# A change to a kernel

A Trainium2 kernel in raw Bass. Each change is traced through the code before it is run; then its result is given, and at the end why.

## The inputs

From the reference program:

~~~python
D_MODEL = 1024
BATCH = 1
SEQ = 1024
DEPTH = 2
DEC_BATCH = 8
DEC_SEQ = 1
PAST_LEN = 256
PAGE_SIZE = 128
MLSTM_HEADS = 4
MLSTM_DV = D_MODEL // 2 // MLSTM_HEADS
MLSTM_DK = MLSTM_DV // 2
MLSTM_CHUNK = 128
FOX_HEADS = 8
FOX_DH = D_MODEL // 2 // FOX_HEADS
Q_BLOCK = 128
RWKV_DH = 64
RWKV_HEADS = D_MODEL // RWKV_DH
RWKV_DECAY_RANK = 64
RWKV_A_RANK = 64
RWKV_G_RANK = 128
FFN_HIDDEN = -(-8 * D_MODEL // (3 * 256)) * 256
EPS = 1e-6
GN_EPS = 64e-5
IN_SIZES = (MLSTM_HEADS * MLSTM_DK, MLSTM_HEADS * MLSTM_DK, MLSTM_HEADS * MLSTM_DV, MLSTM_HEADS * MLSTM_DV,
            MLSTM_HEADS, MLSTM_HEADS, FOX_HEADS * FOX_DH, FOX_HEADS * FOX_DH, FOX_HEADS * FOX_DH, FOX_HEADS)
IN_COLS = sum(IN_SIZES)
MIX_WIDTH = MLSTM_HEADS * MLSTM_DV + FOX_HEADS * FOX_DH
kernel_name = 'mlstm_fox_rwkv7_hybrid_step'
~~~

The reference program's inputs, by name, type and shape:

~~~text
x_prompt: float32 [1, 1024, 1024]
x_sample: float32 [8, 1, 1024]
cache_fox_k: float32 [1, 20, 128, 8, 64]
cache_fox_v: float32 [1, 20, 128, 8, 64]
cache_fox_lf: float32 [1, 20, 128, 8]
state_mlstm_c: float32 [1, 8, 4, 64, 128]
state_mlstm_n: float32 [1, 8, 4, 64]
state_mlstm_m: float32 [1, 8, 4]
state_rwkv_s: float32 [1, 8, 16, 64, 64]
state_rwkv_shift: float32 [1, 8, 1024]
page_table: int32 [8, 2]
norm_g: float32 [2, 4, 1024]
hyb_w_in: float32 [1, 1024, 3088]
mlstm_i_bias: float32 [1, 4]
mlstm_f_bias: float32 [1, 4]
mlstm_out_g: float32 [1, 512]
fox_f_bias: float32 [1, 8]
hyb_w_out: float32 [1, 1024, 1024]
rwkv_mix: float32 [1, 6, 1024]
rwkv_w_r: float32 [1, 1024, 1024]
rwkv_w_k: float32 [1, 1024, 1024]
rwkv_w_v: float32 [1, 1024, 1024]
rwkv_w_o: float32 [1, 1024, 1024]
rwkv_w0: float32 [1, 1024]
rwkv_w1: float32 [1, 1024, 64]
rwkv_w2: float32 [1, 64, 1024]
rwkv_a0: float32 [1, 1024]
rwkv_a1: float32 [1, 1024, 64]
rwkv_a2: float32 [1, 64, 1024]
rwkv_g1: float32 [1, 1024, 128]
rwkv_g2: float32 [1, 128, 1024]
rwkv_k_k: float32 [1, 1024]
rwkv_k_a: float32 [1, 1024]
rwkv_r_k: float32 [1, 16, 64]
rwkv_ln_w: float32 [1, 1024]
rwkv_ln_b: float32 [1, 1024]
ffn_w_gate: float32 [2, 1024, 2816]
ffn_w_up: float32 [2, 1024, 2816]
ffn_w_down: float32 [2, 2816, 1024]
~~~

## The kernel

This version passes the check below. Parts that the changes do not touch are left out, as marked.

~~~python
import math
from contextlib import ExitStack
import numpy as np
import concourse.bass as bass
from concourse import mybir
F32 = mybir.dt.float32
F32R = mybir.dt.float32r
I32 = mybir.dt.int32
ALU = mybir.AluOpType
ACT = mybir.ActivationFunctionType
AX = mybir.AxisListType
P = 128
# ... lines 13 to 15 left out
T = TP + NS
KT = D // P
NCH = 3
CH = T // NCH
NT = TP // P
# ... lines 21 to 32 left out
START = 1
LN2 = math.log(2.0)
class Steps:
# ... lines 36 to 41 left out
    def chain(self, eng, ins, name, n=None):
        ins.then_inc(self.sem, 1)
        eng.wait_ge(self.sem, (self[name] if n is None else self.of(name, n)) + START)
# ... lines 45 to 57 left out
def decoder_step(nc, io):
    with ExitStack() as ctx:
# ... lines 60 to 71 left out
        def start(eng, part):
            for s in sems[part::5]:
                eng.sem_inc(s, START)
# ... lines 75 to 77 left out
        ones = sb("ones", [P, P])
        xT = sb("xT", [P, KT, T])
# ... lines 80 to 108 left out
        ROW = T * 4
# ... lines 110 to 114 left out
        sq = at("s", "sq", [P, 2, T], 0)
        hf = at("s", "hf", [P, 2, T], 0)
        acc = at("s", "acc", [P, T], 2 * ROW)
        sg = at("s", "sg", [P, T], 2 * ROW)
        rstd = at("s", "rstd", [P, T], 3 * ROW)
        lnv = at("s", "lnv", [P, T], 4 * ROW)
        stage = at("s", "stage", [P, 2, T], 3 * ROW)
        PS = ctx.enter_context(nc.psum_tensor("PS", [P, 8, 512], F32))
        def chunks(ap):
            return ap.rearrange("p (c n) -> p c n", c=NCH)
        def banks(u):
            return PS[:, 3 * u:3 * u + 3, 0:CH]
# ... lines 127 to 132 left out
        psum_free = [sem("psum_free0"), sem("psum_free1")]
        act_ready = sem("act_ready")
        hf_ready, hi_ready = sem("hf_ready"), sem("hi_ready")
        sq_ready, sq_used, ss_ready, ln_ready, rstd_ready = (
            sem(s) for s in ("sq_ready", "sq_used", "ss_ready", "ln_ready", "rstd_ready"))
        x_ready = sem("x_ready")
# ... lines 139 to 146 left out
        plan = {}
        def step(name, n0, n1):
            plan[name] = tuple(used)
# ... lines 150 to 165 left out
        def setup_gpsimd(pool):
            pool.memset(w_raw[:, :, :, :], 0.0).then_inc(setup_done, 1)
            pool.memset(ident[:, :], 0.0).then_inc(setup_done, 1)
            pool.memset(ones[:, :], 1.0).then_inc(setup_done, 1)
# ... lines 170 to 177 left out
        vec_loaded, vec_full = sem("vec_loaded"), sem("vec_full")
        x_loaded = [sem("x_loaded0"), sem("x_loaded1")]
        xt_full, xt_free = [sem("xt_full0"), sem("xt_full1")], [sem("xt_free0"), sem("xt_free1")]
        def load_x_sync(sp):
            xp = io["x_prompt"][0].rearrange("(t p) d -> p t d", p=P)
            for half in range(2):
                sp.dma_start(x_in[:, 4 * half:4 * half + 4, :], xp[:, 4 * half:4 * half + 4, :]).then_inc(x_loaded[half], 16)
            sp.dma_start(xs_in[:, :], io["x_sample"][:, 0, :]).then_inc(x_loaded[1], 16)
            for name, shape in (("norm_g", "l i (k p) -> (l i k) p"), ("rwkv_mix", "o i (k p) -> (o i k) p"),
                                ("rwkv_w0", ""), ("rwkv_a0", ""), ("rwkv_k_k", ""), ("rwkv_k_a", ""),
                                ("rwkv_r_k", "o (k h) d -> (o k) (h d)"), ("rwkv_ln_w", ""), ("rwkv_ln_b", ""),
                                ("mlstm_out_g", "")):
                src = io[name].rearrange(shape or "o (k p) -> (o k) p", **({"h": 2} if "h d" in shape else {"p": P}))
                c, n = VEC[name], src.shape[0]
                sp.dma_start(vec_in[c % P:c % P + n, c // P, :], src).then_inc(vec_loaded, 16)
        def load_x_tensor(pe):
            pe.wait_ge(setup_done, 8 + START)
            pe.wait_ge(vec_loaded, 160 + START)
            nc.tensor.transpose(PS[:, 2, 0:P], vec_in[:, 0, :], ident[:, :])
            nc.tensor.transpose(PS[:, 2, P:172], vec_in[0:44, 1, :], ident[0:44, 0:44]).then_inc(vec_full, 1)
            for t in range(NT):
                pe.wait_ge(x_loaded[t // 4], (16 if t < 4 else 32) + START)
                for half in range(2):
                    if t >= 1:
                        pe.wait_ge(xt_free[half], t + START)
                    for k in range(4):
                        mm = nc.tensor.transpose(PS[:, half, P * k:P * k + P],
                                                 x_in[:, t, P * (4 * half + k):P * (4 * half + k) + P], ident[:, :])
                    mm.then_inc(xt_full[half], 1)
            pe.wait_ge(xt_free[0], NT + START)
            for k in range(KT):
                mm = nc.tensor.transpose(PS[:, 0, NS * k:NS * k + NS], xs_in[:, P * k:P * k + P], ident[0:NS, 0:NS])
            mm.then_inc(xt_full[0], 1)
        def x_copy(eng_copy, half, t):
            src = PS[:, half, :].rearrange("p (k n) -> p k n", k=4)
            return eng_copy(xT[:, 4 * half:4 * half + 4, P * t:P * t + P], src)
        def load_x_scalar(act):
            for t in range(NT):
                act.wait_ge(xt_full[0], t + 1 + START)
                x_copy(nc.scalar.copy, 0, t).then_inc(xt_free[0], 1)
            act.wait_ge(xt_full[0], NT + 1 + START)
            nc.scalar.copy(xT[:, :, TP:T], PS[:, 0, 0:KT * NS].rearrange("p (k n) -> p k n", k=KT)).then_inc(xt_free[0], 1)
        def load_x_vector(dve):
            dve.wait_ge(vec_full, 1 + START)
            nc.vector.tensor_copy(vecs[:, :], PS[:, 2, 0:172]).then_inc(gain_in, 1)
            for t in range(NT):
                dve.wait_ge(xt_full[1], t + 1 + START)
                x_copy(nc.vector.tensor_copy, 1, t).then_inc(xt_free[1], 1)
        SUMMED_ON_TENSOR = (2, 4, 6)
        def sum_ready(eng, n):
            if n in SUMMED_ON_TENSOR:
                eng.wait_ge(sq_used, KT * (n + 1) + START)
# ... lines 230 to 237 stand in the diff
                nc.scalar.activation(sq[:, k % 2, :], src[:, k, :], ACT.Square).then_inc(sq_ready, 1)
            if n == 0:
                act.wait_ge(gain_in, 1 + START)
            sum_ready(act, n)
            nc.scalar.activation(chunks(lnv[:, :]), banks(0), ACT.Ln, bias=EPS_C, scale=1.0 / D).then_inc(ln_ready, 1)
            act.wait_ge(ln_ready, n + 1 + START)
            nc.scalar.activation(rstd[:, :], lnv[:, :], ACT.Exp, scale=-0.5).then_inc(rstd_ready, 1)
        def stats_vector(dve, n):
            for k in range(KT):
                g = KT * n + k
                dve.wait_ge(sq_ready, g + 1 + START)
                if k == 0:
                    nc.vector.tensor_copy(acc[:, :], sq[:, k % 2, :]).then_inc(sq_used, 1)
                else:
                    dve.wait_ge(sq_used, g + START)
                    nc.vector.tensor_tensor(acc[:, :], acc[:, :], sq[:, k % 2, :], ALU.add).then_inc(sq_used, 1)
        def stats_tensor(pe, n):
            if n in SUMMED_ON_TENSOR:
                pe.wait_ge(ln_ready, n + START)
                for k in range(KT):
                    pe.wait_ge(sq_ready, KT * n + k + 1 + START)
                    for c in range(NCH):
                        mm = nc.tensor.matmul(PS[:, c, 0:CH], ones[:, :], sq[:, k % 2, CH * c:CH * c + CH], start=(k == 0), stop=(k == KT - 1))
                    mm.then_inc(sq_used, 1)
                return
            pe.wait_ge(sq_used, KT * (n + 1) + START)
            for c in range(NCH):
                mm = nc.tensor.matmul(PS[:, c, 0:CH], ones[:, :], acc[:, CH * c:CH * c + CH], start=True, stop=True)
            mm.then_inc(ss_ready, 1)
        def split_vector(dve, r, make):
            for k in range(KT + 1):
                if k < KT:
                    if k >= 2:
                        dve.wait_ge(act_ready, KT * r + k - 1 + START)
                    make(k).then_inc(hf_ready, 1)
                if k >= 1:
                    dve.wait_ge(hf_ready, KT * r + k + START)
                    dve.wait_ge(hi_ready, KT * r + k + START)
                    nc.vector.tensor_tensor(act_lo[:, k - 1, :], hf[:, (k - 1) % 2, :],
                                            act_hi[:, k - 1, :].bitcast(F32), ALU.subtract).then_inc(act_ready, 1)
        def split_scalar(act, r):
            for k in range(KT):
                act.wait_ge(hf_ready, KT * r + k + 1 + START)
                nc.scalar.copy(act_hi[:, k, :], hf[:, k % 2, :]).then_inc(hi_ready, 1)
        def normed(dve, n):
            dve.wait_ge(rstd_ready, n + 1 + START)
            dve.wait_ge(gain_in, 1 + START)
            return lambda k: nc.vector.scalar_tensor_tensor(hf[:, k % 2, :], xT[:, k, :], gains[:, n, k:k + 1],
                                                            rstd[:, :], ALU.mult, ALU.mult)
        add_t = sem("add_t")
        def add_normed_vector(dve, n, m):
            dve.wait_ge(rstd_ready, n + 1 + START)
            for k in range(KT + 1):
                if k < KT:
                    if k >= 2:
                        dve.wait_ge(x_ready, KT * m + k - 1 + START)
                    nc.vector.scalar_tensor_tensor(hf[:, k % 2, :], oT[:, k, :], gains[:, n, k:k + 1], rstd[:, :],
                                                   ALU.mult, ALU.mult).then_inc(add_t, 1)
                if k >= 1:
                    dve.wait_ge(add_t, KT * m + k + START)
                    nc.vector.tensor_tensor(xT[:, k - 1, :], xT[:, k - 1, :], hf[:, (k - 1) % 2, :],
                                            ALU.add).then_inc(x_ready, 1)
        def load_w(sp, u, k, src, dst=None):
            sp.wait_ge(w_split[u], k + START)
            sp.dma_start(w_raw[:, u, 0:src.shape[1], :] if dst is None else dst, src).then_inc(w_loaded[u], 16)
        def split_w(pool, u, k, kts, hi_count):
            pool.wait_ge(w_loaded[u], 16 * (k + 1) + START)
            pool.wait_ge(psum_full[u], k + START)
            pool.sem_inc(w_turn, 1)
            nc.gpsimd.tensor_copy(w_hi[:, u, 0:kts, :], w_raw[:, u, 0:kts, :]).then_inc(w_hi_done, 1)
            pool.wait_ge(w_hi_done, hi_count + START)
            nc.gpsimd.tensor_tensor(w_lo[:, u, 0:kts, :], w_raw[:, u, 0:kts, :],
                                    w_hi[:, u, 0:kts, :].bitcast(F32), ALU.subtract).then_inc(w_split[u], 1)
        def split_pairs(pool, name, pairs, kts, k_off=0):
            k0, k1 = plan[name][0] + k_off, plan[name][1] + k_off
            with pool.Fori(0, pairs) as i:
                split_w(pool, 0, k0 + i, kts, k0 + k1 + 2 * i + 1)
                split_w(pool, 1, k1 + i, kts, k0 + k1 + 2 * i + 2)
        def tile_products(pe, u, k, hi, lo, kts, ready, ready_base):
            pe.wait_ge(w_split[u], k + 1 + START)
            pe.wait_ge(psum_free[u], k + START)
            for kt in range(kts):
                pe.wait_ge(ready, ready_base + kt + 1 + START)
                for part, (w, x) in enumerate(((w_hi, hi), (w_hi, lo), (w_lo, hi))):
                    for c in range(NCH):
                        mm = nc.tensor.matmul(PS[:, 3 * u + c, 0:CH], w[:, u, kt, :], x[:, kt, CH * c:CH * c + CH],
                                              start=(kt == 0 and part == 0), stop=(kt == kts - 1 and part == 2))
            mm.then_inc(psum_full[u], 1)
        def gemm_tensor(pe, name, pairs, r, k_off=0):
            k0, k1 = plan[name][0] + k_off, plan[name][1] + k_off
# ... lines 328 to 330 left out
        def load_pairs(sp, name, pairs, w, c0=0, k_off=0):
            k0, k1 = plan[name][0] + k_off, plan[name][1] + k_off
# ... lines 333 to 335 left out
        def store_scalar(act, name, pairs, dst, row0, s0, func=ACT.Copy, k_off=0):
            k0, k1 = plan[name][0] + k_off, plan[name][1] + k_off
            with act.Fori(0, pairs) as i:
                for u, k in ((0, k0), (1, k1)):
                    act.wait_ge(psum_full[u], k + i + 1 + START)
                    act.wait_ge(stored[u], (i + s0) * 16 + START)
                    nc.scalar.activation(chunks(stage[:, u, :]), banks(u), func).then_inc(psum_free[u], 1)
                    act.wait_ge(psum_free[u], k + i + 1 + START)
                    act.dma_start(dst[bass.ds(i * (2 * P) + (row0 + P * u), P), :], stage[:, u, :]).then_inc(stored[u], 16)
        def keep_scalar(act, name):
            k0, k1 = plan[name]
            with act.Fori(0, KT // 2) as i:
                for u, k in ((0, k0), (1, k1)):
                    act.wait_ge(psum_full[u], k + i + 1 + START)
                    nc.scalar.copy(oT[:, bass.ds(2 * i + u, 1), :].rearrange("p o (c n) -> p (o c) n", c=NCH), banks(u)).then_inc(psum_free[u], 1)
# ... lines 351 to 353 left out
        def ffn_groups(eng, body):
            with eng.Fori(0, HGROUPS) as g:
                body(g, HG)
            body(HGROUPS, HREST)
        def ffn_sync(sp, l):
            name = f"ffn{l}"
            k0, k1 = plan[name]
# ... lines 361 to 369 left out
        def ffn_gpsimd(pool, l):
            k0, k1 = plan[f"ffn{l}"]
# ... lines 372 to 377 left out
        def ffn_tensor(pe, l, r):
            k0, k1 = plan[f"ffn{l}"]
# ... lines 380 to 387 left out
        def ffn_scalar(act, l):
            k0, k1 = plan[f"ffn{l}"]
            h0 = l * HT
            def body(g, n):
                with act.Fori(0, n) as i:
                    act.wait_ge(psum_full[0], g * 8 + (i + (k0 + 1)) + START)
                    act.wait_ge(hid_ready, g * HG + (i + h0) + START)
                    nc.scalar.activation(chunks(sg[:, :]), banks(0), ACT.Silu).then_inc(psum_free[0], 1)
                    act.wait_ge(psum_free[1], g * 8 + (i + (k1 + 1)) + START)
                    nc.scalar.copy(hid_hi[:, bass.ds(i, 1), :], hf[:, 0:1, :]).then_inc(hid_hi_ready, 1)
            ffn_groups(act, body)
        def ffn_vector(dve, l, m):
            k0, k1 = plan[f"ffn{l}"]
# ... lines 401 to 404 left out
            def body(g, n):
                with dve.Fori(0, n) as i:
                    dve.wait_ge(psum_free[0], g * 8 + (i + (k0 + 1)) + START)
                    dve.wait_ge(psum_full[1], g * 8 + (i + (k1 + 1)) + START)
                    nc.vector.tensor_tensor(chunks(hf[:, 0, :]), banks(1), chunks(sg[:, :]), ALU.mult).then_inc(psum_free[1], 1)
# ... lines 410 to 412 left out
                with dve.Fori(0, KT // 2) as i:
                    for u, k in ((0, k0), (1, k1)):
                        dve.wait_ge(psum_full[u], g * 8 + (i + (k + n + 1)) + START)
                        tile = oT[:, bass.ds(2 * i + u, 1), :].rearrange("p o (c n) -> p (o c) n", c=NCH)
                        nc.vector.tensor_tensor(tile, banks(u), tile, ALU.add).then_inc(psum_free[u], 1)
# ... lines 418 to 422 left out
        g_ig, g_lf, g_ff, g_t0, g_t1, g_b, g_M, g_wi = (
            at("h", n, [FH, T], i * ROW) for i, n in enumerate(("g_ig", "g_lf", "g_ff", "g_t0", "g_t1", "g_b", "g_M", "g_wi")))
# ... lines 425 to 480 left out
        def gates_scalar(act):
# ... lines 482 to 484 left out
            GA.chain(act, nc.scalar.activation(row(g_ig[0:MH, :]), PS[0:MH, 0:3, 0:CH], ACT.Identity, bias=bias_i[:, :]), "ig")
            GA.chain(act, nc.scalar.copy(row(g_t0[0:MH, :]), PS[32:32 + MH, 0:3, 0:CH]), "mf")
            nc.scalar.copy(row(g_ff[:, :]), PS[64:64 + FH, 0:3, 0:CH]).then_inc(psum_free[0], 1)
            act.wait_ge(psum_free[0], 1 + START)
# ... lines 489 to 539 left out
        def proj_stored(eng, *tiles):
            for u in range(2):
                last = [t for t in tiles if t % 2 == u]
                if last:
                    eng.wait_ge(stored[u], 16 * (max(last) // 2 + 1) + START)
# ... lines 545 to 558 left out
        ml_den, ml_r, ml_r2, ml_ss, ml_t, ml_ln, ml_rs, ml_fac, ml_abs = (
            at("s", n, [P, NT], 10912 + 32 * i) for i, n in enumerate("ml_den ml_r ml_r2 ml_ss ml_t ml_ln ml_rs ml_fac ml_abs".split()))
# ... lines 561 to 563 left out
        ON_SCALAR = {0: "va0", 1: "va1", 3: "e", 11: "num0", 12: "num1", 13: "num2", 14: "sq abs", 16: "ln rs"}
# ... lines 565 to 573 left out
        def ml_free(eng, name):
            r = MT.names.index(name)
            if r >= 2:
# ... lines 577 to 579 left out
                eng.wait_ge(owner.sem, owner[kept] + START)
            else:
                eng.wait_ge(cols_done, 3 + START)
# ... lines 583 to 635 left out
        def hybrid_tensor(pe):
# ... lines 637 to 654 left out
            def keys_values(n, j):
# ... lines 656 to 658 left out
                for i, c in enumerate(range(*C_GROUPS[j])):
                    ins = mm(PS[0:DK, ml_bank(f"C{j}.{n}"), AV * i:AV * i + AV], ml_kw[:, c, :], ml_va[:, c, 0:AV], start=True, stop=True)
                ins.then_inc(MT.sem, 1)
            def numerators(n, j):
# ... lines 663 to 665 left out
                for i, c in enumerate(range(*C_GROUPS[j])):
# ... lines 667 to 676 left out
            for t in range(GT):
                u, k, _, _ = gate_tile(t)
                pe.wait_ge(w_split[u], k + 1 + START)
                pe.wait_ge(psum_free[u], k + START)
                for kt in range(KT):
                    for part, (w, x) in enumerate(((w_hi, act_hi), (w_hi, act_lo), (w_lo, act_hi))):
                        for c in range(NCH):
                            ins = mm(PS[:, 3 * u + c, 0:CH], w[:, u, kt, :], x[:, kt, CH * c:CH * c + CH],
# ... lines 685 to 703 left out
        def hybrid_scalar(act):
            for g in range(SLOTS):
# ... lines 706 to 708 left out
                for n, s in heads_at(g):
# ... lines 710 to 730 left out
                    if s == 14:
                        act.wait_ge(MA.sem, MA[f"num2.{n}"] + START)
                        nc.scalar.activation(ml_sq[:, :, :], ml_num[:, :, 0:DV], ACT.Square).then_inc(MA.sem, 1)
# ... lines 734 to 741 left out
                if g % KT == KT - 1:
# ... lines 743 to 745 left out
                    nc.scalar.activation(chunks(stage[:, u, :]), banks(u), ACT.Sigmoid if 8 <= t < 12 else ACT.Copy).then_inc(psum_free[u], 1)
                    act.wait_ge(psum_free[u], k + 1 + START)
                    act.dma_start(proj[row:row + P, :], stage[:, u, :]).then_inc(stored[u], 16)
        def hybrid_vector(dve):
# ... lines 750 to 753 left out
            for g in range(SLOTS):
                for n, s in heads_at(g):
# ... lines 756 to 765 left out
                    if s in (7, 8, 9):
# ... lines 767 to 770 left out
                        for i, c in enumerate(range(*C_GROUPS[j])):
# ... lines 772 to 798 left out
        fx_in_q, fx_in_k, fx_in_v = ([at("h", f"fx_{n}0", [P, TP], 3 * ROW + 4096 * i), at("hl", f"fx_{n}1", [P, TP], 4096 * i)]
                                     for i, n in enumerate("qkv"))
# ... lines 801 to 809 left out
        fx_part, fx_min, fx_sum, fx_inv = (at("h", f"fx_{n}", [P, FSTEPS, 2], 256 * i) for i, n in enumerate("part min sum inv".split()))
# ... lines 811 to 855 left out
        def ring_free(eng, name):
            r = ring.index(name)
            if r >= 2:
                owner = FV if ring[r - 2] in FV.names else FA
                eng.wait_ge(owner.sem, owner[ring[r - 2]] + START)
        def fox_sync(sp):
            sp.wait_ge(ml_stored, 16 * MH + START)
            for p in range(FP + 2):
                x = p % 2
                if p < FP:
                    proj_stored(sp, 12 + 3 * p, 13 + 3 * p, 14 + 3 * p)
                    if p == 1:
                        sp.wait_ge(psum_full[1], plan["out0"][1] + START)
# ... lines 869 to 878 left out
        def fox_gpsimd(pool):
            for p in range(FP):
# ... lines 881 to 884 left out
                if p == 1:
                    pool.wait_ge(psum_full[1], plan["out0"][1] + START)
# ... lines 887 to 893 left out
        def fox_tensor(pe):
            mm = nc.tensor.matmul
            pe.wait_ge(psum_free[0], plan["out0"][0] + START)
            pe.wait_ge(psum_free[1], plan["out0"][1] + START)
            def turn_kv(p, n, h):
                ring_free(pe, f"{n}{p}.{h}")
                src = (fx_in_v if n == "v" else fx_in_k)[p % 2]
                for i in range(4):
                    ins = nc.tensor.transpose(PS[:, ring_bank(f"{n}{p}.{h}"), P * i:P * i + P], src[:, 512 * h + P * i:512 * h + P * i + P], ident[:, :])
# ... lines 903 to 1118 left out
        EA = Steps(sem("d_act"), "tm rep winter wintra em exp pt of0 of1 sq ln rs".split())
        EV = Steps(sem("d_dve"), ("lfm m di da kw nt n ct c cq cs nq ns e4 m4 qk self ld bias st self8 max neg inv pr "
                                  "w0 w1 w2 w3 dsum dneg dabs dmax dinv h hn hm0 hm1 hm2 hm3").split())
        def dec0_sync(sp):
# ... lines 1123 to 1125 left out
            sp.wait_ge(stored[0], 16 * (plan["out0"][0] - 1) + START)
            sp.wait_ge(stored[1], 16 * plan["out0"][1] + START)
# ... lines 1128 to 1171 left out
        def dec0_gpsimd(pool):
# ... lines 1173 to 1177 left out
            EP.chain(pool, pool.affine_select(out=d_tri[:, :], in_=ones[:, :], compare_op=ALU.is_ge, fill=0.0,
# ... lines 1179 to 1185 left out
        def dec0_tensor(pe):
# ... lines 1187 to 1197 left out
            nc.tensor.matmul(PS[:, 7, BF:2 * BF], ones[0:FH, :], d_ld[:, :, :].rearrange("p b h -> p (b h)"), start=False, stop=True)
            nc.tensor.matmul(PS[:, 7, 0:BF], d_tri[:, :], d_lf[:, 0, :], start=True, stop=False)
            nc.tensor.matmul(PS[:, 7, 0:BF], ones[:, :], d_lf[:, 1, :], start=False, stop=False)
            nc.tensor.matmul(PS[:, 7, 0:BF], ones[0:FH, :], d_ld[:, :, :].rearrange("p b h -> p (b h)"), start=False, stop=True).then_inc(ET.sem, 1)
# ... lines 1202 to 1229 left out
        def dec0_scalar(act):
# ... lines 1231 to 1247 left out
            EA.chain(act, nc.scalar.activation(d_sq[:, :], d_h[:, :], ACT.Square, accum_out=SS), "sq")
# ... lines 1249 to 1273 left out
            c(ts(d_par[:, DV + 1:DV + 2], d_par[:, DV + 1:DV + 2], 1.0 / R4, None, ALU.mult), "e4")
            c(ts(d_par[:, DV + 2:DV + 3], MN, 1.0 / R4, None, ALU.mult), "m4")
            c(tt(d_qk[:, :], d_tm[:, 1536:2048], d_tm[:, 2048:2560], ALU.mult), "qk")
            c(nc.vector.tensor_reduce(d_self[:, :], d_qk[:, :].rearrange("p (h d) -> p h d", h=FH), AX.X, ALU.add), "self")
            c(tt(d_ld[:, :, :], ident[0:FH, 0:FH].rearrange("p (o h) -> p o h", o=1).broadcast_to([FH, NS, FH]),
                 g_ff[:, TP:T].rearrange("p (b o) -> p b o", o=1).broadcast_to([FH, NS, FH]), ALU.mult), "ld")
            for i in range(NP):
                b, p = i // NPAGES, i % NPAGES
                dve.wait_ge(d_q_in[b % 2], 16 * (b // 2 + 1) + START)
                dve.wait_ge(d_k_in[i % 2], 16 * (i // 2 + 1) + START)
                if i:
                    dve.wait_ge(d_sc_done, i + START)
                tt(d_kq[:, :], d_k[i % 2][:, :], d_qb[b % 2][:, :], ALU.mult).then_inc(d_kq_done, 1)
                dve.wait_ge(d_kq_done, i + 1 + START)
                nc.vector.tensor_reduce(d_sc[:, p, FH * b:FH * b + FH], d_kq[:, :].rearrange("p (h d) -> p h d", h=FH), AX.X, ALU.add).then_inc(d_sc_done, 1)
            dve.wait_ge(d_sc_done, NP + START)
            dve.wait_ge(ET.sem, ET["bias"] + START)
            c(stt(d_sc[:, :, :], d_sc[:, :, :], DH ** -0.5, PS[:, 7, 0:2 * BF].rearrange("p (n b) -> p n b", n=NPAGES), ALU.mult, ALU.add), "bias")
            dve.wait_ge(ET.sem, ET["st"] + START)
            dve.wait_ge(d_self_in, 16 + START)
            c(nc.vector.tensor_copy(d_st[:, 0:2 * PAGE], PS[0:BF, 0, 0:2 * PAGE]), "st")
            c(ts(d_st[:, 2 * PAGE:2 * PAGE + 1], d_st[:, 2 * PAGE:2 * PAGE + 1], DH ** -0.5, None, ALU.mult), "self8")
            c(nc.vector.tensor_reduce(d_inv[:, :], d_st[:, :], AX.X, ALU.max), "max")
            c(ts(d_max[:, :], d_inv[:, :], -1.0, None, ALU.mult), "neg")
            dve.wait_ge(EA.sem, EA["exp"] + START)
            c(nc.vector.reciprocal(d_inv[:, :], d_sumw[:, :]), "inv")
            c(ts(d_pr[:, :], d_pr[:, :], d_inv[:, :], None, ALU.mult), "pr")
            dve.wait_ge(d_wself_in, 16 + START)
            for j in range(4):
                c(tt(d_w2[:, j, :, :], ident[0:NS, 0:NS].rearrange("p (b o) -> p b o", o=1).broadcast_to([NS, NS, 2]),
                     d_wself[:, 2 * j:2 * j + 2].rearrange("p (o e) -> p o e", o=1).broadcast_to([NS, NS, 2]), ALU.mult), f"w{j}")
            dve.wait_ge(ET.sem, ET["sum"] + START)
            c(nc.vector.tensor_copy(d_sum[:, :], PS[0:BH, 3, 0:DV + 3]), "dsum")
            c(ts(DN, d_sum[:, DV:DV + 1], -1.0, None, ALU.mult), "dneg")
            c(tt(DN, DN, d_sum[:, DV:DV + 1], ALU.max), "dabs")
            c(tt(DX, DN, d_sum[:, DV + 1:DV + 2], ALU.max), "dmax")
            c(nc.vector.reciprocal(RI, DX), "dinv")
            c(ts(d_h[:, :], d_sum[:, 0:DV], RI, None, ALU.mult), "h")
            dve.wait_ge(EA.sem, EA["rs"] + START)
            c(ts(d_hn[:, :], d_h[:, :], RS, None, ALU.mult), "hn")
            dve.wait_ge(ET.sem, ET["hm"] + START)
            for h in range(MH):
                c(stt(d_hm[:, h, :], PS[:, 4, 0:BH].rearrange("p (b h) -> p b h", h=MH)[:, :, h], vec("mlstm_out_g", h),
                      d_fm[:, 8 + h, :], ALU.mult, ALU.mult), f"hm{h}")
        mix_in = [sem("mix_in0"), sem("mix_in1")]
        def mix_sync(sp, n, src):
            for half in range(2):
                sp.dma_start(oT[:, 4 * half:4 * half + 4, :], src.rearrange("(k p) t -> p k t", p=P)[:, 4 * half:4 * half + 4, :]).then_inc(mix_in[half], 16)
        def mix_split_vector(dve, r, n):
            def make(k):
                if k % 4 == 0:
                    dve.wait_ge(mix_in[k // 4], 16 * n + 16 + START)
# ... lines 1326 to 1332 stand in the diff
        lora = at("s", "lora", [P, T], 2 * ROW)
        rw = dram("rw", [6 * D, T])
        RW = {n: i * D for i, n in enumerate("rkvsag")}
        mix2 = dram("mix2", [D, T])
        sh_loaded, sh_turned, h_ready, xx_ready, sh_full, sh_kept, sh_stored = (
            sem(s) for s in ("sh_loaded", "sh_turned", "h_ready", "xx_ready", "sh_full", "sh_kept", "sh_stored"))
        w2_loaded, lora_ready = sem("w2_loaded"), sem("lora_ready")
        z_full, z_free = [sem("z_full0"), sem("z_full1")], [sem("z_free0"), sem("z_free1")]
        w2_in = at("s", "w2_in", [P, D], 0)
        MIXES = (("w", 1), ("a", 4), ("g", 5), ("r", 0), ("k", 2), ("v", 3))
        LORA = {"w": ("rwkv_w1", "rwkv_w2", 64, ACT.Tanh, "s"), "a": ("rwkv_a1", "rwkv_a2", 64, ACT.Copy, "a"),
                "g": ("rwkv_g1", "rwkv_g2", 128, ACT.Sigmoid, "g")}
        R0 = 3
        S0 = 12
        kt_of = lambda name: io[name][0].rearrange("(k p) n -> p k n", p=P)
        def shift_sync(sp):
            sp.wait_ge(psum_full[1], plan["a_w"][1] + START)
            sp.dma_start(sh_in[:, :], io["state_rwkv_shift"][0]).then_inc(sh_loaded, 16)
        def shift_tensor(pe):
            pe.wait_ge(sh_loaded, 16 + START)
            for k in range(KT):
                mm = nc.tensor.transpose(PS[:, 6, NS * k:NS * k + NS], sh_in[:, P * k:P * k + P], ident[0:NS, 0:NS])
            mm.then_inc(sh_turned, 1)
            pe.wait_ge(xx_ready, 3 + START)
            for k in range(KT):
                mm = nc.tensor.transpose(PS[0:NS + 1, 6 + k // 4, P * (k % 4):P * (k % 4) + P], oT[:, k, TP - 1:T], ident[:, :])
            mm.then_inc(sh_full, 1)
        def shift_vector(dve):
            dve.wait_ge(rstd_ready, 5 + START)
            for k in range(KT):
                mm = nc.vector.scalar_tensor_tensor(oT[:, k, :], xT[:, k, :], gains[:, 4, k:k + 1], rstd[:, :], ALU.mult, ALU.mult)
                mm.then_inc(h_ready, 1)
            dve.wait_ge(h_ready, KT + START)
            dve.wait_ge(psum_free[1], plan["a_w"][1] + START)
            nc.vector.tensor_tensor(xx[:, :, 1:TP], oT[:, :, 0:TP - 1], oT[:, :, 1:TP], ALU.subtract).then_inc(xx_ready, 1)
            nc.vector.tensor_scalar(xx[:, :, 0:1], oT[:, :, 0:1], -1.0, None, ALU.mult).then_inc(xx_ready, 1)
            dve.wait_ge(sh_turned, 1 + START)
            nc.vector.tensor_tensor(xx[:, :, TP:T], PS[:, 6, 0:KT * NS].rearrange("p (k n) -> p k n", k=KT),
                                    oT[:, :, TP:T], ALU.subtract).then_inc(xx_ready, 1)
            dve.wait_ge(xx_ready, 3 + START)
        def shift_scalar(act):
            act.wait_ge(sh_full, 1 + START)
            act.wait_ge(sq_used, KT * 5 + START)
            nc.scalar.copy(sh_out[:, :].rearrange("p (b n) -> p b n", b=2), PS[0:NS + 1, 6:8, :]).then_inc(sh_kept, 1)
            act.wait_ge(sh_kept, 1 + START)
            act.dma_start(io["p_rwkv_shift"][0], sh_out[0:1, :]).then_inc(sh_stored, 16)
            act.dma_start(io["s_rwkv_shift"][0], sh_out[1:NS + 1, :]).then_inc(sh_stored, 16)
        def mixes_sync(sp):
            nl = 0
            for n, (m, _) in enumerate(MIXES):
                if m in LORA:
                    w1, w2, rank = LORA[m][:3]
                    load_w(sp, 0, plan[f"a_{m}"][0], kt_of(w1), w_raw[:, 0, :, 0:rank])
# ... lines 1386 to 1389 left out
        def mixes_gpsimd(pool):
            for m, _ in MIXES:
                k0, k1 = plan[f"a_{m}"]
# ... lines 1393 to 1396 left out
        def mixes_tensor(pe):
            for n, (m, _) in enumerate(MIXES):
# ... lines 1399 to 1403 left out
                tile_products(pe, 0, plan[f"a_{m}"][0], act_hi, act_lo, KT, act_ready, KT * r)
                pe.wait_ge(lora_ready, n + 1 + START)
                pe.wait_ge(w2_loaded, 16 * n + 16 + START)
                for j in range(KT):
# ... lines 1408 to 1410 left out
                    for c in range(NCH):
                        mm = nc.tensor.matmul(PS[:, 3 * u + c, 0:CH], w2_in[0:rank, P * j:P * j + P], lora[0:rank, CH * c:CH * c + CH],
# ... lines 1413 to 1416 left out
        def mixes_scalar(act):
            stores = S0
            for n, (m, _) in enumerate(MIXES):
                r = R0 + n
                if n:
                    for u in range(2):
                        act.wait_ge(psum_full[u], plan[f"a_{m}"][u] + START)
# ... lines 1424 to 1429 left out
                k0 = plan[f"a_{m}"][0]
# ... lines 1431 to 1435 left out
                nc.scalar.activation(chunks(lora[:, :])[0:rank], PS[0:rank, 0:3, 0:CH], func).then_inc(psum_free[0], 1)
                act.wait_ge(psum_free[0], k0 + 1 + START)
# ... lines 1438 to 1451 left out
        def mixes_vector(dve):
            for n, (m, i) in enumerate(MIXES):
                if n:
                    for u in range(2):
                        dve.wait_ge(psum_full[u], plan[f"a_{m}"][u] + START)
# ... lines 1457 to 1488 left out
        q_y, q_sq, q_rs = (room(f"q_{n}", [P, GP, P], "weights") for n in ("y", "sq", "rs"))
# ... lines 1490 to 1498 left out
        d_bd = {m: nc.alloc_sbuf_tensor_at(f"d_bd{m}", [P, P], F32, offset=slots["w_raw"] + 512 * i) for i, m in enumerate((2, 4, 8, 16))}
        d_lev = {m: nc.alloc_sbuf_tensor_at(f"d_lev{m}", [P, P], F32, offset=slots["w_raw"] + 4096 + 512 * i) for i, m in enumerate((1, 2, 4, 8, 16))}
# ... lines 1501 to 1506 left out
        BA = Order(sem("sc_act"), "t:s sq:s pe0:s iP:s D:n t4:i ln:s rs:s ysq:o t8:i yln:o yrs:o t16:i tV:s nc:s n:s t32:i tB:s w21:i x21:i t64:i y:n f:s tK:s t2:s rkc:s", AHEAD, -2, ITEMS + 1, ITEMS)
# ... lines 1508 to 1510 left out
        ZA = Steps(sem("z_act"), "sq ln rs".split())
        ZT = Steps(sem("z_pe"), "ss bon".split())
        ZV = Steps(sem("z_dve"), "k1 kp ss kkn b rk bv".split())
        GM = Steps(sem("b_masks"), [f"bd{m}{x}" for m in (2, 4, 8, 16, 32, 64) for x in "ab"] + ["strict"] + [f"{x}{m}" for m in (1, 2, 4, 8, 16) for x in ("lev", "up")]
                   + "incl cen ones reset S".split())
# ... lines 1516 to 1527 left out
        def scan_sync(sp):
            sp.wait_ge(SC["region"], 1 + START)
            tile = lambda ap: ap.rearrange("(q p) t -> p q t", p=P)
            for k in range(-4, ITEMS + 1):
# ... lines 1532 to 1545 left out
                if k == 4:
                    sp.wait_ge(ZV.sem, ZV["bv"] + START)
                    for i, src in enumerate((z_kp, z_kk, z_b, z_bv)):
                        sp.dma_start(tile(rsam[i]), src[:, :, :]).then_inc(SC["z_out"], 16)
# ... lines 1550 to 1561 left out
        def scan_gpsimd(pool):
            tt = nc.gpsimd.tensor_tensor
            for u in range(2):
                pool.wait_ge(psum_free[u], plan["out1"][u] + START)
                pool.wait_ge(stored[u], 16 * 36 + START)
            pool.sem_inc(SC["region"], 1)
            for m in (2, 4, 8, 16, 32, 64):
                view = d_bd[m][:, :].rearrange("p (q i) -> p q i", i=m)
                GM.chain(pool, pool.affine_select(out=view, in_=ones[:, :].rearrange("p (q i) -> p q i", i=m), compare_op=ALU.is_ge, fill=0.0,
# ... lines 1571 to 1573 left out
            GM.chain(pool, pool.affine_select(out=m_strict[:, :], in_=ones[:, :], compare_op=ALU.is_ge, fill=0.0,
# ... lines 1575 to 1578 left out
            GM.chain(pool, pool.affine_select(out=m_incl[:, :], in_=ones[:, :], compare_op=ALU.is_ge, fill=0.0,
                                              base=0, pattern=[[1, P]], channel_multiplier=-1), "incl")
            GM.chain(pool, nc.gpsimd.tensor_scalar(m_cen[:, :], m_bd64[:, :], -1.0 / DH, None, ALU.mult), "cen")
            GM.chain(pool, pool.memset(m_reset[:, :, :], 1.0), "ones")
# ... lines 1583 to 1641 left out
        def scan_tensor(pe):
            mm = nc.tensor.matmul
            def turn(src):
                for q in range(GP):
                    ins = nc.tensor.transpose(PS[:, 4, P * q:P * q + P], src[:, q, :], ident[:, :])
                return ins
            def sums(mask, src, b):
                return mm(PS[:, b, :], mask[:, :], wide(src), start=True, stop=True)
# ... lines 1650 to 1666 left out
            for k in range(-2, ITEMS + 1):
# ... lines 1668 to 1676 left out
                        pe.wait_ge(BV.sem, BV.of("S", n - 1))
# ... lines 1678 to 1689 left out
                if live_s:
                    pe.wait_ge(BA.sem, BA.of("sq", s))
# ... lines 1692 to 1824 left out
                if k in (0, 2):
                    pe.wait_ge(BA.sem, BA.of("tK", s))
                    if k == 0:
                        pe.wait_ge(ZA.sem, ZA["sq"] + START)
# ... lines 1829 to 1832 left out
            pe.wait_ge(BV.sem, BV.of("S", ITEMS - 1))
# ... lines 1834 to 1837 left out
        def scan_scalar(act):
            AC = nc.scalar.activation
            nc.scalar.preload_act_table_set("natural_log_exp_and_others")
            for k in range(-2, ITEMS + 1):
# ... lines 1842 to 1848 left out
                if live_s:
# ... lines 1850 to 1859 left out
                    AC(f_ns[:, :, :], f_kk[:, :, :], ACT.Square).then_inc(BA.sem, BA.turn("sq", s))
# ... lines 1861 to 1871 left out
                if k == 0:
                    act.wait_ge(ZP.sem, ZP["kk"] + START)
                    AC(z_ns[:, :, :], z_kk[:, :, :], ACT.Square).then_inc(ZA.sem, 1)
# ... lines 1875 to 1886 left out
                if live_o:
                    act.wait_ge(BP.sem, BP.of("pcen", o))
                    AC(q_sq[:, :, :], bank(5), ACT.Square).then_inc(BA.sem, BA.turn("ysq", o))
# ... lines 1890 to 1943 left out
        def scan_vector(dve):
# ... lines 1945 to 1948 left out
            for l, m in enumerate((1, 2, 4, 8, 16)):
# ... lines 1950 to 2025 left out
                    tt(new, new, column(c_D[:, n % 2, :]).broadcast_to([P, GP, DH]), ALU.mult).then_inc(BV.sem, BV.turn("S", n))
# ... lines 2027 to 2068 left out
        QA = Steps(sem("e_act"), "k0 k1 w sq ln rs yk".split())
        QV = Steps(sem("e_dve"), "ta sa sw sb s1 vk s2 tr y mu1 mu2 yc yw yb ye yg".split())
        def rwd_sync(sp):
            tile = lambda ap: ap.rearrange("(k p) t -> p k t", p=P)
            for i, n in enumerate(QN[0:4]):
# ... lines 2074 to 2080 left out
            for r in range(2):
                sp.wait_ge(QA.sem, QA[f"k{r}"] + START)
                for i, n in enumerate(QN[4 * r:4 * r + 4]):
# ... lines 2084 to 2100 left out
        def rwd_scalar(act):
# ... lines 2102 to 2107 left out
            QA.chain(act, nc.scalar.activation(e_sq[:, :], e_y[:, :], ACT.Square, accum_out=e_var[:, :]), "sq")
# ... lines 2109 to 2112 left out
        def rwd_vector(dve):
# ... lines 2114 to 2120 left out
            dve.wait_ge(e_rows_in, 16 * 8 + START)
            c(tt(t, S, by_k(R["k"]), ALU.mult), "ta")
            c(nc.vector.tensor_reduce(e_sa[:, :], t, AX.X, ALU.add), "sa")
            dve.wait_ge(QA.sem, QA["w"] + START)
            c(tt(S, S, by_k(e_w), ALU.mult), "sw")
            c(tt(t, by_v(e_sa), by_k(R["b"]), ALU.mult), "sb")
            c(tt(S, S, t, ALU.subtract), "s1")
            c(tt(t, by_v(R["v"]), by_k(R["p"]), ALU.mult), "vk")
            c(tt(S, S, t, ALU.add), "s2")
            c(tt(t, S, by_k(R["r"]), ALU.mult), "tr")
            c(nc.vector.tensor_reduce(e_y[:, :], t, AX.X, ALU.add), "y")
            c(nc.vector.tensor_reduce(e_mu[:, :], e_y[:, :], AX.X, ALU.add), "mu1")
            c(ts(e_mu[:, :], e_mu[:, :], 1.0 / DH, None, ALU.mult), "mu2")
            c(ts(e_y[:, :], e_y[:, :], e_mu[:, :], None, ALU.subtract), "yc")
            dve.wait_ge(QA.sem, QA["sq"] + START)
            dve.wait_ge(e_par_in, 16 * 2 * NS + START)
            c(tt(e_y[:, :], e_y[:, :], e_lnw[:, :], ALU.mult), "yw")
            dve.wait_ge(QA.sem, QA["rs"] + START)
            c(stt(e_y[:, :], e_y[:, :], e_rs[:, :], e_lnb[:, :], ALU.mult, ALU.add), "yb")
            c(tt(e_y[:, :], e_y[:, :], R["e"][:, :], ALU.add), "ye")
            c(tt(e_y[:, :], e_y[:, :], R["g"][:, :], ALU.mult), "yg")
        y_out = at("h", "y_out", [P, NT, D], 0)
        ys_out = at("s", "ys_out", [NS, D], 0)
        y_full, y_free = [sem("y_full0"), sem("y_full1")], [sem("y_free0"), sem("y_free1")]
        y_stored = sem("y_stored")
        def y_tensor(pe):
            pe.wait_ge(x_ready, 4 * KT + START)
            for t in range(NT + 1):
                for half in range(2):
                    if t >= 1:
                        pe.wait_ge(y_free[half], t + START)
                    n = P if t < NT else NS
                    for k in range(4):
                        mm = nc.tensor.transpose(PS[0:n, half, P * k:P * k + P], xT[:, 4 * half + k, P * t:P * t + n], ident[:, :])
                    mm.then_inc(y_full[half], 1)
        def y_copy(eng, half, copy):
            eng.wait_ge(x_ready, 4 * KT + START)
            for t in range(NT + 1):
                eng.wait_ge(y_full[half], t + 1 + START)
                if t < NT:
                    copy(y_out[:, t, 512 * half:512 * half + 512], PS[:, half, :]).then_inc(y_free[half], 1)
                else:
                    copy(ys_out[:, 512 * half:512 * half + 512], PS[0:NS, half, :]).then_inc(y_free[half], 1)
        def y_sync(sp):
            for t in range(NT + 1):
                for half in range(2):
                    sp.wait_ge(y_free[half], t + 1 + START)
                if t < NT:
                    sp.dma_start(io["y_prompt"][0, P * t:P * t + P, :], y_out[:, t, :]).then_inc(y_stored, 16)
                else:
                    sp.dma_start(io["y_sample"][:, 0, :], ys_out[:, :]).then_inc(y_stored, 16)
# ... lines 2172 to 2178 stand in the diff
            load_x_sync(sp)
            gates_sync(sp)
            hybrid_sync(sp)
            fox_sync(sp)
            dec0_sync(sp)
            dec0_end(sp)
            mix_sync(sp, 0, mix)
            load_pairs(sp, "out0", 4, w_out)
            ffn_sync(sp, 0)
            shift_sync(sp)
            mixes_sync(sp)
            scan_sync(sp)
            rwd_sync(sp)
            mix_sync(sp, 1, mix2)
            load_pairs(sp, "out1", 4, kt_of("rwkv_w_o"))
            ffn_sync(sp, 1)
            y_sync(sp)
        @block.gpsimd
        def _(pool):
            start(pool, 1)
            setup_gpsimd(pool)
            gates_gpsimd(pool)
            hybrid_gpsimd(pool)
            fox_gpsimd(pool)
            dec0_gpsimd(pool)
            split_pairs(pool, "out0", 4, KT)
            ffn_gpsimd(pool, 0)
            mixes_gpsimd(pool)
            scan_gpsimd(pool)
            split_pairs(pool, "out1", 4, KT)
            ffn_gpsimd(pool, 1)
        @block.tensor
        def _(pe):
            start(pe, 2)
            load_x_tensor(pe)
            stats_tensor(pe, 0)
            gates_tensor(pe, 0)
            hybrid_tensor(pe)
            fox_tensor(pe)
            dec0_tensor(pe)
            gemm_tensor(pe, "out0", 4, 1)
            stats_tensor(pe, 1)
            stats_tensor(pe, 2)
            ffn_tensor(pe, 0, 2)
            stats_tensor(pe, 3)
            stats_tensor(pe, 4)
            shift_tensor(pe)
            mixes_tensor(pe)
            scan_tensor(pe)
            rwd_tensor(pe)
            gemm_tensor(pe, "out1", 4, 9)
            stats_tensor(pe, 5)
            stats_tensor(pe, 6)
            ffn_tensor(pe, 1, 10)
            stats_tensor(pe, 7)
            y_tensor(pe)
        @block.scalar
        def _(act):
            start(act, 3)
            load_x_scalar(act)
            stats_scalar(act, 0, xT, x_sem)
            split_scalar(act, 0)
            gates_scalar(act)
            hybrid_scalar(act)
            fox_scalar(act)
            dec0_scalar(act)
# ... lines 2245 to 2255 stand in the diff
            rwd_scalar(act)
# ... lines 2257 to 2263 stand in the diff
            y_copy(act, 0, nc.scalar.copy)
        @block.vector
        def _(dve):
            start(dve, 4)
            load_x_vector(dve)
            stats_vector(dve, 0)
            split_vector(dve, 0, normed(dve, 0))
            gates_vector(dve)
            gates_cols_vector(dve)
            hybrid_vector(dve)
            fox_vector(dve)
            dec0_vector(dve)
            mix_split_vector(dve, 1, 0)
            stats_vector(dve, 1)
            add_normed_vector(dve, 1, 0)
            split_vector(dve, 2, normed(dve, 2))
            ffn_vector(dve, 0, 2)
            stats_vector(dve, 3)
            add_normed_vector(dve, 3, 1)
            shift_vector(dve)
            mixes_vector(dve)
            scan_vector(dve)
            rwd_vector(dve)
            mix_split_vector(dve, 9, 1)
            stats_vector(dve, 5)
            add_normed_vector(dve, 5, 2)
            split_vector(dve, 10, normed(dve, 6))
            ffn_vector(dve, 1, 10)
            stats_vector(dve, 7)
            add_normed_vector(dve, 7, 3)
            y_copy(dve, 1, nc.vector.tensor_copy)
_INS = ['x_prompt', 'x_sample', 'cache_fox_k', 'cache_fox_v', 'cache_fox_lf', 'state_mlstm_c', 'state_mlstm_n',
    'state_mlstm_m', 'state_rwkv_s', 'state_rwkv_shift', 'page_table', 'norm_g', 'hyb_w_in', 'mlstm_i_bias',
    'mlstm_f_bias', 'mlstm_out_g', 'fox_f_bias', 'hyb_w_out', 'rwkv_mix', 'rwkv_w_r', 'rwkv_w_k', 'rwkv_w_v',
    'rwkv_w_o', 'rwkv_w0', 'rwkv_w1', 'rwkv_w2', 'rwkv_a0', 'rwkv_a1', 'rwkv_a2', 'rwkv_g1', 'rwkv_g2',
    'rwkv_k_k', 'rwkv_k_a', 'rwkv_r_k', 'rwkv_ln_w', 'rwkv_ln_b', 'ffn_w_gate', 'ffn_w_up', 'ffn_w_down']
_OUTS = [('y_prompt', (1, 1024, 1024)), ('y_sample', (8, 1, 1024)), ('p_fox_k', (1, 1, 1024, 8, 64)),
    ('p_fox_v', (1, 1, 1024, 8, 64)), ('p_fox_lf', (1, 1, 1024, 8)), ('p_mlstm_c', (1, 1, 4, 64, 128)),
    ('p_mlstm_n', (1, 1, 4, 64)), ('p_mlstm_m', (1, 1, 4)), ('p_rwkv_s', (1, 1, 16, 64, 64)),
    ('p_rwkv_shift', (1, 1, 1024)), ('s_fox_k', (1, 8, 1, 8, 64)), ('s_fox_v', (1, 8, 1, 8, 64)),
    ('s_fox_lf', (1, 8, 1, 8)), ('s_mlstm_c', (1, 8, 4, 64, 128)), ('s_mlstm_n', (1, 8, 4, 64)),
    ('s_mlstm_m', (1, 8, 4)), ('s_rwkv_s', (1, 8, 16, 64, 64)), ('s_rwkv_shift', (1, 8, 1024))]
def kernel(**inputs):
    import numpy as _np
    import concourse.bacc as _bacc
    from concourse import mybir as _mybir
    from concourse.bass_utils import run_bass_kernel_spmd as _run
    nc = _bacc.Bacc("TRN2", target_bir_lowering=False, num_devices=1)
    arrays, io = {}, {}
    for name in _INS:
        a = _np.ascontiguousarray(inputs[name])
        arrays[f"in_{name}_dram"] = a
        io[name] = nc.dram_tensor(f"in_{name}_dram", a.shape, _mybir.dt.from_np(a.dtype), kind="ExternalInput").ap()
    for i, (name, shape) in enumerate(_OUTS):
        io[name] = nc.dram_tensor(f"out_{i}_dram", shape, _mybir.dt.float32, kind="ExternalOutput").ap()
# ... lines 2319 to 2321 left out
~~~

## The check

Each version is built for the chip and then run in the instruction-level simulator with its race detector on. The run must end, and the outputs must be finite and agree with the reference within bounds. A version can fail by a data race, a semaphore race, a deadlock, NaN or inf, wrong values, a read of memory that it has not written, or a refusal by the build. The simulator fills memory that was never written with NaN and refuses most reads of bytes that still belong to an earlier tile. The race detector takes semaphore waits and drains, with what follows from them, as order. Queue order serves between TensorE's matmuls and transposes, except in the row-tile case below; on another engine it does not order a compute instruction's write after an earlier compute instruction's read, whatever the distance. It also counts as data races, when nothing orders them, two engines on one PSUM bank and 32-partition quadrant, reads included; two matmuls from different row tiles of one tiling mode into one bank and quadrant; and two Pool instructions in which different Q7 cores both read or both write the same 16 partitions, the cores being counted from each operand's start partition. A wait on an engine's compute instruction covers its earlier compute instructions. Most reads of SBUF or PSUM bytes last written under another tensor's name are refused, padding included.

## Change 1, to the kernel above

~~~diff
--- before.py
+++ after.py
@@ -230,8 +230,8 @@
             else:
                 eng.wait_ge(ss_ready, sum(x not in SUMMED_ON_TENSOR for x in range(n + 1)) + START)
         def stats_scalar(act, n, src, wait_source):
-            wait_source(act)
             for k in range(KT):
+                wait_source(act, k)
                 g = KT * n + k
                 if g >= 2:
                     act.wait_ge(sq_used, g - 1 + START)
@@ -1326,7 +1326,7 @@
                 return nc.vector.tensor_copy(hf[:, k % 2, :], oT[:, k, :])
             split_vector(dve, r, make)
         def after(name):
-            return lambda eng: [eng.wait_ge(psum_free[u], plan[name][u] + START) for u in range(2)]
+            return lambda eng, k: k or [eng.wait_ge(psum_free[u], plan[name][u] + START) for u in range(2)]
         xx = at("h", "xx", [P, KT, T], 0)
         sh_in = at("hl", "sh_in", [NS, D], 0)
         sh_out = at("s", "sh_out", [NS + 1, D], 2 * ROW)
@@ -2172,7 +2172,7 @@
             sp.wait_ge(y_stored, 16 * (NT + 1) + START)
             sp.wait_ge(sh_stored, 32 + START)
         block = ctx.enter_context(nc.Block())
-        x_sem = lambda eng: [eng.wait_ge(s, (NT + (1 if i == 0 else 0)) + START) for i, s in enumerate(xt_free)]
+        x_sem = lambda eng, k: k or [eng.wait_ge(s, (NT + (1 if i == 0 else 0)) + START) for i, s in enumerate(xt_free)]
         @block.sync
         def _(sp):
             start(sp, 0)
@@ -2245,11 +2245,11 @@
             split_scalar(act, 1)
             keep_scalar(act, "out0")
             stats_scalar(act, 1, oT, after("ffn0"))
-            stats_scalar(act, 2, xT, lambda eng: eng.wait_ge(x_ready, KT + START))
+            stats_scalar(act, 2, xT, lambda eng, k: eng.wait_ge(x_ready, 0 * KT + k + 1 + START))
             split_scalar(act, 2)
             ffn_scalar(act, 0)
             stats_scalar(act, 3, oT, after("a_w"))
-            stats_scalar(act, 4, xT, lambda eng: eng.wait_ge(x_ready, 2 * KT + START))
+            stats_scalar(act, 4, xT, lambda eng, k: eng.wait_ge(x_ready, 1 * KT + k + 1 + START))
             shift_scalar(act)
             mixes_scalar(act)
             scan_scalar(act)
@@ -2257,7 +2257,7 @@
             split_scalar(act, 9)
             keep_scalar(act, "out1")
             stats_scalar(act, 5, oT, after("ffn1"))
-            stats_scalar(act, 6, xT, lambda eng: eng.wait_ge(x_ready, 3 * KT + START))
+            stats_scalar(act, 6, xT, lambda eng, k: eng.wait_ge(x_ready, 2 * KT + k + 1 + START))
             split_scalar(act, 10)
             ffn_scalar(act, 1)
             stats_scalar(act, 7, oT, after("end"))
~~~

### Trace

1. The hunks, in order.
- Hunk 1: `wait_source` moves into the `k` loop of `stats_scalar` and takes `k`. It touches the ScalarE waits before each Square of `src[:, k, :]` into `sq[:, k % 2, :]`.
- Hunk 2: `after(name)` waits on `psum_free[u]` only when `k` is 0.
- Hunk 3: `x_sem` waits on `xt_free` only when `k` is 0.
- Hunks 4 and 5: for n = 2, 4, 6 the wait on `x_ready` becomes `m*KT + k + 1 + START`, with m = 0, 1, 2. KT is 8 and START is 1.

2. Hunks 2 and 3. At `k = 0`, `k or [...]` evaluates the list and emits the same waits, ahead of the `sq_used` wait as before. At `k = 1..7` it returns `k` and emits nothing. For n = 0, 1, 3, 5, 7 the instruction stream is unchanged.

3. The read of `xT[:, k, :]` at n = 2. `add_normed_vector(dve, 1, 0)` writes `xT[:, k - 1, :]` with `.then_inc(x_ready, 1)`. The add of tile j brings `x_ready` to j + 2. The new wait for Square k is `k + 1 + START` = k + 2, which gives 2 for k = 0, 6 for k = 4 and 9 for k = 7. Each matches the add of its own tile. For m = 1 the add of tile 0 gives 10 and the wait is 8 + 0 + 1 + 1 = 10. For m = 2 both are 18. After the `START` increment that `start` makes, only VectorE increments `x_ready` in the printed lines, so each later value has one source. The `xT` read is ordered.

4. The write side. Does `sq` share bytes with something VectorE is still using? The allocations read `sq = at("s", "sq", [P, 2, T], 0)` and `hf = at("s", "hf", [P, 2, T], 0)`. Region, shape and offset are equal, so `sq[:, 0, :]` is `hf[:, 0, :]` (bytes 0 to ROW) and `sq[:, 1, :]` is `hf[:, 1, :]`. `add_normed_vector` uses both slots of `hf` for its whole loop. The old wait, `x_ready >= KT + START` = 9, held every Square until the last add had read `hf[:, 1, :]`.

5. VectorE's stream for m = 0, by hand.
- k = 0: the product writes `hf0`, `add_t` = 2.
- k = 1: the product writes `hf1`, `add_t` = 3. The add of tile 0 reads `hf0`, `x_ready` = 2.
- k = 2: `dve.wait_ge(x_ready, KT * m + k - 1 + START)` waits for 2, then the product writes `hf0`. The add of tile 1 reads `hf1`, `x_ready` = 3.
- k = 3: waits for 3, writes `hf1`. The add of tile 2 reads `hf0`.
- k = 7: writes `hf1`. At k = 8 the last add reads it, `x_ready` = 9.

6. ScalarE's stream for n = 2. At k = 0 it waits for `x_ready >= 2`. Then g = 16 and it waits for `sq_used >= 16`. `stats_vector(dve, 1)` has already brought `sq_used` to 17, earlier in VectorE's program than `add_normed_vector`, so this wait holds nothing back. The Square then writes `sq[:, 0, :]`. VectorE's product at k = 2 is released by the same value, `x_ready >= 2`, and writes `hf[:, 0, :]`, the same bytes. VectorE waits on no ScalarE semaphore inside the loop: `rstd_ready >= 3` belongs to the previous stats round. ScalarE does not wait on `add_t`. The Trainium skill page "Trainium Architecture — The Big Picture" states that the engines run in parallel and are ordered only by semaphores. The two writes are therefore unordered.

7. What follows from it. If the Square lands before the product, TensorE's `matmul(..., sq[:, k % 2, ...])`, released by `sq_ready >= 18`, reads bytes that VectorE is overwriting as `hf`. If it lands after, the add of tile 2 reads squares under the name `hf`. Either read could be refused as another tensor's bytes, but both come after the pair of writes in step 6. The same clash repeats at k = 1 on slot 1: the wait is `x_ready >= 3` and `sq_used >= 17`, both matching the release of VectorE's product at k = 3.

8. The remaining places. The TensorE write to `PS[:, c, 0:CH]` at n = 2 still stands behind `pe.wait_ge(ln_ready, n + START)`, which covers the earlier Ln read of `banks(0)`. The `rstd` write comes after all eight Squares, so after `x_ready >= 9`, which covers VectorE's last product reading `rstd`. No deadlock arises, since VectorE's loop waits only on its own semaphores. Rounds n = 4 and n = 6 have the same overlap with m = 1 and m = 2, later in the run. The body of `at` is left out; the printed arguments are identical for both tensors.

9. Weighing. The new waits cover the `xT` reads but drop the guard on the shared `sq`/`hf` bytes. The unordered pair, ScalarE's first Square at n = 2 and VectorE's product at k = 2, exists on every schedule and precedes any read of those bytes. A refused read under the other name is the second candidate, and wrong values come last. The forecast is a data race in SBUF.

Verdict before the run: it fails with a data race (chance of passing: 3 in 100).

### Result

The version failed with a data race.

~~~text
RaceCondition: Single-core race (core 0)
WRITE(sq_62) without proper synchronization with prior op WRITE(hf_63) which is DVE instruction #555, but this WRITE is only synchronized with DVE instructions through #554.
Prior Instruction I-20659 : DVE TensorScalarPtr wait:S[x_ready]>=2 out=[dt.float32@hf_63_set:[[2064, 128], [1, 1032]]] in=[dt.float32@oT_59_set+2064:[[8256, 128], [1, 1032]], dt.float32@vecs_55_set+10:[[172, 128], [1, 1]], dt.float32@rstd_66_set:[[1032, 128], [1, 1032]]] op0=AluOpType.mult reverse0=False op1=AluOpType.mult reverse1=False apply_transpose=False is_tensor_scalar_addr=False is_scalar_tensor_tensor=True is_tensor_tensor_scan=False negate_second_output=False  update:S[add_t]++1
Current Instruction I-17635 : ACT Activation wait:S[sq_used]>=16 out=[dt.float32@sq_62_set:[[2064, 128], [1, 1032]]] in=[dt.float32@xT_51_set:[[8256, 128], [1, 1032]], 0, 1, 0] func=ActivationFunctionType.Square  update:S[sq_ready]++1
~~~

## Trying a fix

Step 6 found it: the Square writing `sq_62` after `sq_used>=16` is unordered with DVE #555, the product writing `hf_63` after `x_ready>=2`. The repair must give rounds 2, 4 and 6 other bytes; idle `acc` and `lnv` keep the per-tile waits useful, unlike waiting on VectorE's loop.

~~~diff
--- before.py
+++ after.py
@@ -225,4 +225,6 @@
                 x_copy(nc.vector.tensor_copy, 1, t).then_inc(xt_free[1], 1)
         SUMMED_ON_TENSOR = (2, 4, 6)
+        def sq_tile(n, k):
+            return (acc, lnv)[k % 2][:, :] if n in SUMMED_ON_TENSOR else sq[:, k % 2, :]
         def sum_ready(eng, n):
             if n in SUMMED_ON_TENSOR:
@@ -236,5 +238,5 @@
                 if g >= 2:
                     act.wait_ge(sq_used, g - 1 + START)
-                nc.scalar.activation(sq[:, k % 2, :], src[:, k, :], ACT.Square).then_inc(sq_ready, 1)
+                nc.scalar.activation(sq_tile(n, k), src[:, k, :], ACT.Square).then_inc(sq_ready, 1)
             if n == 0:
                 act.wait_ge(gain_in, 1 + START)
@@ -258,5 +260,5 @@
                     pe.wait_ge(sq_ready, KT * n + k + 1 + START)
                     for c in range(NCH):
-                        mm = nc.tensor.matmul(PS[:, c, 0:CH], ones[:, :], sq[:, k % 2, CH * c:CH * c + CH], start=(k == 0), stop=(k == KT - 1))
+                        mm = nc.tensor.matmul(PS[:, c, 0:CH], ones[:, :], sq_tile(n, k)[:, CH * c:CH * c + CH], start=(k == 0), stop=(k == KT - 1))
                     mm.then_inc(sq_used, 1)
                 return
~~~

The Squares no longer touch `hf`. The previous Ln waited for the `acc` matmuls, and `x_ready` for tile 0 follows VectorE's wait on `rstd_ready`, hence the Exp that read `lnv`. `sq_used` orders slot reuse, the new Ln and `sh_out`. The remaining risk is a left-out user of rows 2 or 4 of the region, or a left-out wait that leaned on the old timing; both look unlikely beside the closed race. Chance of passing: 88 in 100.

The patched version passed the check.

The run confirms that the unordered pair is gone and that no left-out line objects; the patched version was not run on a chip. It cures the fault: the Squares of rounds 2, 4 and 6 use bytes that `add_normed_vector` leaves alone. Other bytes for the Squares are not the only repair, as the word "must" before the patch has it: the old wait on VectorE's whole loop also orders the writes, but it takes the change back. No wait is added and the per-tile waits stay. What it gives up is `acc` and `lnv` as free space while those rounds sum. The printed lines show no other place to mend.

## Why change 1 failed

The deciding rule is that two engines' writes to the same bytes need an order between them. The Trainium skill page "Trainium Architecture — The Big Picture" states that engines are synchronized only through semaphores. Before the change, `eng.wait_ge(x_ready, KT + START)` held every Square of round 2 until VectorE's last add had read `hf`. A chip could be harmed too, depending on timing (not run): the add of tile 2 may take squares, or the matmul may sum products.

The trace in hindsight. Steps 4 and 6 decided it, and both hold: the equal allocations of `sq` and `hf`, then one `x_ready` value releasing both writes.

Two clauses are wrong; neither changes the verdict. Step 7 says that both waits at k = 1 match the release of VectorE's product at k = 3: only `x_ready >= 3` does, while `sq_used >= 17` was reached before `add_normed_vector` began. Steps 7 and 9 place every read of those bytes after both writes, but nothing orders TensorE's matmul after VectorE's product, or the add of tile 2 after ScalarE's Square; only a read that would be refused under the other name must follow both writes.

Step 4 rested on the left-out body of `at`, as step 8 notes; the message confirms that the two tensors overlap. The doubt in steps 7 and 9 about a refused read is settled: the pair of writes is met first. The further clashes named, slot 1 at k = 1 and rounds 4 and 6, were not reached in the failing run and are absent from the patched version, where those Squares no longer write `sq`.

To carry over. When a wait on a producer's whole loop is split into per-tile waits, check the consumer's output buffer as well as its input: compare its region, offset and size with every buffer the producer still uses in the rest of that loop.
